# A change to a kernel

A Trainium2 kernel in Tile. Each change is traced through the code before it is run; then its result is given, and at the end why.

## The inputs

From the reference program:

~~~python
D_MODEL = 1024
BATCH = 1
SEQ = 1024
DEPTH = 1
POOL_WINDOWS = (2, 4, 8, 16)
N_POOL_GROUPS = len(POOL_WINDOWS)
POOL_GROUP_DIM = D_MODEL // 8
POOL_W = N_POOL_GROUPS * POOL_GROUP_DIM
FOX_HEADS = 8
FOX_HEAD_DIM = 64
FOX_W = FOX_HEADS * FOX_HEAD_DIM
Q_BLOCK = 128
OFF_POOL = 0
OFF_Q = OFF_POOL + POOL_W
OFF_K = OFF_Q + FOX_W
OFF_V = OFF_K + FOX_W
OFF_F = OFF_V + FOX_W
OFF_GP = OFF_F + FOX_HEADS
OFF_GF = OFF_GP + D_MODEL
IN_W = OFF_GF + D_MODEL
N_MEM = 256
X_HEADS = 4
X_HEAD_DIM = 128
X_W = X_HEADS * X_HEAD_DIM
D_FF = 2816
CONV_WIDTH = 3
RMS_EPS = 1e-6
kernel_name = "hybrid_pool_fox_memxattn_convffn"
_drawn_inputs = setup_inputs
def setup_inputs(seed: int = 0) -> dict:
    key = jax.random.key(seed)
    ks = jax.random.split(key, 32)
    L, D = DEPTH, D_MODEL
    f32 = jnp.float32
    def nrm(k, shape, fan_in):
        return jax.random.normal(k, shape, f32) * (fan_in ** -0.5)
    def gain(k):
        return 1.0 + 0.05 * jax.random.normal(k, (L, D), f32)
    b_forget = (jnp.linspace(1.0, 5.0, FOX_HEADS, dtype=f32)[None, :]
                + 0.1 * jax.random.normal(ks[5], (L, FOX_HEADS), f32))
    return {
        "x": jax.random.normal(ks[0], (BATCH, SEQ, D), f32),
        "mem": jax.random.normal(ks[1], (BATCH, N_MEM, D), f32),
        "mix_pre_g": gain(ks[2]),
        "mix_post_g": gain(ks[3]),
        "w_in": nrm(ks[4], (L, D, IN_W), D),
        "b_forget": b_forget,
        "pool_w": nrm(ks[6], (L, N_POOL_GROUPS, POOL_GROUP_DIM, POOL_GROUP_DIM), POOL_GROUP_DIM),
        "pool_scale": 1.0 + 0.1 * jax.random.normal(ks[7], (L, POOL_W), f32),
        "w_pool_br": nrm(ks[8], (L, POOL_W, D), POOL_W),
        "w_fox_br": nrm(ks[9], (L, FOX_W, D), FOX_W),
        "w_mix_out": nrm(ks[10], (L, D, D), D),
        "xa_pre_g": gain(ks[11]),
        "xa_post_g": gain(ks[12]),
        "mem_g": gain(ks[13]),
        "w_xq": nrm(ks[14], (L, D, X_W), D),
        "w_xkv": nrm(ks[15], (L, D, 2 * X_W), D),
        "w_xo": nrm(ks[16], (L, X_W, D), X_W),
        "ffn_pre_g": gain(ks[17]),
        "ffn_post_g": gain(ks[18]),
        "w_up": nrm(ks[19], (L, D, 2 * D_FF), D),
        "conv_w": nrm(ks[20], (L, CONV_WIDTH, 2 * D_FF), CONV_WIDTH),
        "conv_b": 0.01 * jax.random.normal(ks[21], (L, 2 * D_FF), f32),
        "w_down": nrm(ks[22], (L, D_FF, D), D_FF),
    }
def setup_inputs(seed=0):
    import zlib
    import numpy as np
    out = dict(_drawn_inputs(seed))
    spreads = {}
    factors = {'conv_b': 7.643}
    for name, (base, spread) in spreads.items():
        noise = np.random.default_rng([zlib.crc32(name.encode()), seed]).standard_normal(out[name].shape)
        drawn = base * np.exp(spread * noise) if base else spread * noise
        out[name] = __import__('jax').numpy.asarray(drawn.astype(out[name].dtype))
    for name, factor in factors.items():
        out[name] = (out[name] * factor).astype(out[name].dtype)
    return out
~~~

## The kernel

This version passes the check below. Parts that the changes do not touch are left out, as marked.

~~~python
import math
from contextlib import ExitStack
import concourse.bass as bass
import concourse.tile as tile
from concourse import mybir
from concourse.masks import make_identity
from concourse._compat import with_exitstack
F32 = mybir.dt.float32
F32R = mybir.dt.float32r
BF16 = mybir.dt.bfloat16
AF = mybir.ActivationFunctionType
ALU = mybir.AluOpType
AX = mybir.AxisListType
P = 128
S = 1024
D = 1024
M = 256
NH = 8
DH = 64
XH = 4
FF = 2816
NJ = FF // P
KT = D // P
NT = S // P
# ... lines 25 to 29 left out
def hybrid_kernel(ctx, tc, out, x, mem, gains, b_forget, w_fm, w_v0, w_v1, pool_w, pool_scale,
# ... lines 31 to 33 left out
    const = ctx.enter_context(tc.tile_pool(name="const", bufs=1))
    sm = ctx.enter_context(tc.tile_pool(name="sm", bufs=16))
    hp = ctx.enter_context(tc.tile_pool(name="hp", bufs=4))
    wp = ctx.enter_context(tc.tile_pool(name="wp", bufs=2))
    ap = ctx.enter_context(tc.tile_pool(name="ap", bufs=28))
    ps = ctx.enter_context(tc.tile_pool(name="ps", bufs=4, space=bass.MemoryType.PSUM))
    dram = ctx.enter_context(tc.tile_pool(name="dram", bufs=1, space=bass.MemoryType.DRAM))
    mix_post_g, mix_pre_g, xa_pre_g, xa_post_g, mem_g, ffn_pre_g, ffn_post_g = (
        gains[k] for k in ("mix_post", "mix_pre", "xa_pre", "xa_post", "mem", "ffn_pre", "ffn_post"))
    uid = [0]
    def nm(s):
        uid[0] += 1
        return f"{s}_{uid[0]}"
    def slot(shape=(P, 1024), dt=F32, s="a"):
        return ap.tile(list(shape), dt, tag="A", name=nm(s))
    def hslot(s="h"):
# ... lines 50 to 70 stand in the diff
        nc.tensor.matmul(o, ll, rh, start=False, stop=stop)
    ident = const.tile([P, P], F32, name="ident")
    make_identity(nc, ident)
    identb = const.tile([P, P], BF16, name="identb")
    nc.vector.tensor_copy(identb, ident)
    maskb = const.tile([P, P], BF16, name="maskb")
    nc.gpsimd.memset(maskb, 0.0)
    nc.gpsimd.affine_select(out=maskb, in_=maskb, compare_op=ALU.is_ge, fill=NEG, base=0,
                            pattern=[[-1, P]], channel_multiplier=1)
    mhalf = const.tile([P, 1], F32, name="mhalf")
# ... lines 81 to 85 left out
    cwt = const.tile([P, 3, 2 * NJ], F32, name="cwt")
    nc.sync.dma_start(out=cwt, in_=conv_w)
    cbt = const.tile([P, 2 * NJ], F32, name="cbt")
# ... lines 89 to 93 left out
    def gain_tile(g):
        t = slot(s="g")
        nc.sync.dma_start(out=t, in_=g.partition_broadcast(P))
        return t
# ... lines 98 to 103 left out
    def norm_to(h, src, g):
        ss = small()
        nc.scalar.activation(h, src, AF.Square, accum_out=ss)
        r = rstd_of(ss)
        nc.vector.scalar_tensor_tensor(h, src, r, g, ALU.mult, ALU.mult)
    def transpose_pair(pair, dst, cols):
        for k2 in range(KT // 2):
            b = bank("q").rearrange("p (k t) -> p k t", k=2)
            for kk in range(2):
                for t in range(2):
                    nc.tensor.transpose(b[:, kk, t * P:(t + 1) * P],
                                        pair[t][:, (2 * k2 + kk) * P:(2 * k2 + kk + 1) * P], ident)
            hi, lo = dst(k2)
            split(hi, lo, b)
    def feature_major(w, hT, o, halves=(0, 1), nk=KT, off=0):
        wh, wl = w
        for k in range(nk):
            ks = slice((off + k) * P, (off + k + 1) * P)
            st, sp = k == 0, k == nk - 1
            for h in halves:
                nc.tensor.matmul(o[h], wh[:, ks], hT[h][0][:, k], start=st, stop=False)
            for h in halves:
                nc.tensor.matmul(o[h], wh[:, ks], hT[h][1][:, k], start=False, stop=False)
            for h in halves:
                nc.tensor.matmul(o[h], wl[:, ks], hT[h][0][:, k], start=False, stop=sp)
    h1 = [(hslot(), hslot()) for _ in range(2)]
    g = gain_tile(mix_pre_g)
    xr = [slot(s="x") for _ in range(3)]
    hr = [slot(s="hn") for _ in range(4)]
    wv = [(slot(dt=F32R, s="wvh"), slot(dt=F32R, s="wvl")) for _ in range(4)]
    vt = [[slot((P, 2, 4, P), F32R, s="v") for _ in range(4)] for _ in range(2)]
    def load_wv(src, n):
        for c in range(4):
            raw = wp.tile([P, 1024], F32, tag="wr", name=nm("wr"))
            nc.sync.dma_start(out=raw[:, :2 * n], in_=src[c])
# ... lines 139 to 145 stand in the diff
        ov = o[:, :256].rearrange("p (h d) -> p h d", d=DH)
        v = vt[half][t // 2][:, t % 2]
        split(v[:, :, :DH], v[:, :, DH:], ov)
        if half == 0:
            nc.vector.tensor_add(zf[:, t], o[:, 256:256 + NH], bf_bc)
    for t in range(NT):
        if t == 1:
            load_wv(w_v0, VF)
        xt, h = xr[t % 3], hr[t % 4]
        nc.sync.dma_start(out=xt, in_=x[t * P:(t + 1) * P, :])
        norm_to(h, xt, g)
        if t % 2:
            half, c0 = t // 4, (t % 4 - 1) * P
            transpose_pair((hr[(t - 1) % 4], h),
                           lambda k2: tuple(h1[half][j][:, 2 * k2:2 * k2 + 2, c0:c0 + 256] for j in range(2)),
                           None)
# ... lines 162 to 188 stand in the diff
        b = bank("q")
        for t in range(4):
            nc.tensor.transpose(b[:NH, t * P:(t + 1) * P], lfv[:, hf * 4 + t], ident)
        nc.vector.tensor_tensor_scan(ct[:, hf * 512:(hf + 1) * 512], on8, b[:NH], 0.0 if hf == 0 else ct[:, 511:512],
                                     ALU.mult, ALU.add)
    nc.vector.tensor_copy(cs[0:NH], ct)
    nc.vector.tensor_tensor(cs[32:32 + NH], ct, f32(cs[0:NH]), ALU.subtract)
    nc.vector.tensor_scalar(cs[64:64 + NH], f32(cs[0:NH]), -1.0, None, ALU.mult)
    nc.vector.tensor_scalar(cs[96:96 + NH], f32(cs[32:32 + NH]), -1.0, None, ALU.mult)
    load_wv(w_v1, 256)
    for t in range(NT):
        v_tile(t, 1, 256)
    qs = [slot((P, S), F32R, s="qs") for _ in range(2)]
    qe = [slot((P, S), F32R, s="qe") for _ in range(2)]
# ... lines 203 to 311 stand in the diff
        while sh < win:
            nxt = bufs[lv % 2]
            nc.vector.tensor_copy(nxt[:, :sh], cur[:, :sh])
            nc.vector.tensor_add(nxt[:, sh:], cur[:, sh:], cur[:, :S - sh])
            cur, sh, lv = nxt, sh * 2, lv + 1
        pld = bufs[lv % 2]
        nc.vector.scalar_tensor_tensor(pld[:, win - 1:], cur[:, win - 1:], 1.0 / win, u[:, win - 1:],
                                       ALU.mult, ALU.subtract)
        nc.vector.tensor_tensor(pld[:, :win - 1], cur[:, :win - 1], rcnt[:, :win - 1], ALU.mult)
        nc.vector.tensor_tensor(pld[:, :win - 1], pld[:, :win - 1], u[:, :win - 1], ALU.subtract)
        ph, pl = slot((P, S), F32R, s="ph"), slot((P, S), F32R, s="pl")
        split(ph, pl, pld)
# ... lines 324 to 349 stand in the diff
            for hf in range(2):
                combine(m, slice(hf * 512, (hf + 1) * 512), sg, ob[hf])
    def put(m, c, sg, b):
        nc.vector.tensor_mul(t1[m][:, c], b, sg[:, c])
# ... lines 354 to 366 stand in the diff
        r = rstd_of(ss)
        nc.vector.scalar_tensor_tensor(y, y, r, g, ALU.mult, ALU.mult)
        nc.vector.tensor_add(xt, xt, y)
    def sum2(s2):
        s1 = small()
        nc.gpsimd.tensor_add(s1, s2[:, 0:1], s2[:, 1:2])
        return s1
    g_post, g_pre = gain_tile(mix_post_g), gain_tile(xa_pre_g)
    h2 = [(hslot(), hslot()) for _ in range(2)]
    msr = [slot((P, 2, 512), F32R, s="ms") for _ in range(2)]
    for half in range(2):
        c = slice(half * 512, (half + 1) * 512)
        ys = [slot(s="y") for _ in range(4)]
# ... lines 380 to 393 stand in the diff
                    split(msp[:, 0], msp[:, 1], t1[k][:, c])
                    ns = slice(kk * 512, (kk + 1) * 512)
                    for t in range(4):
                        tt = slice(t * P, (t + 1) * P)
                        mm3(acc[t], msp[:, 0, tt], msp[:, 1, tt], wh[:, ns], wl[:, ns], k == 0, k == KT - 1)
            for t in range(4):
                nc.scalar.activation(junk, acc[t], AF.Square, accum_out=s2s[t][:, n:n + 1])
                nc.vector.tensor_copy(ys[t][:, n * 512:(n + 1) * 512], acc[t])
        for t in range(4):
            tg = half * 4 + t
            xt = slot(s="xr")
            nc.sync.dma_start(out=xt, in_=x[tg * P:(tg + 1) * P, :])
            post_norm_add(ys[t], sum2(s2s[t]), g_post, xt)
            nc.sync.dma_start(out=x1d[tg * P:(tg + 1) * P, :], in_=xt)
            norm_to(ys[t], xt, g_pre)
            if t % 2:
# ... lines 410 to 438 stand in the diff
                mh, ml = (mT[k // 4][j][:, k % 4, t * P:(t + 1) * P] for j in range(2))
                ns = slice(kk * 512, (kk + 1) * 512)
                mm3(acc[t], mh, ml, w[0][:, ns], w[1][:, ns], k == 0, k == KT - 1)
    for t in range(2):
        split(vx[0][:, t], vx[1][:, t], acc[t])
# ... lines 444 to 451 stand in the diff
            nc.vector.scalar_tensor_tensor(xq[hf][h][:, 1], o[hf], scale, f32(xq[hf][h][:, 0]),
                                           ALU.mult, ALU.subtract)
    woh, wol = hslot("woh"), hslot("wol")
    wohv, wolv = (w.rearrange("p k n -> p (k n)").rearrange("p (k n) -> p k n", k=4) for w in (woh, wol))
    for k in range(4):
        raw = wp.tile([P, 1024], F32, tag="wr", name=nm("wr"))
        nc.sync.dma_start(out=raw, in_=w_xo[k * P:(k + 1) * P, :])
        split(wohv[:, k], wolv[:, k], raw)
# ... lines 460 to 560 stand in the diff
                tt = slice(t * P, (t + 1) * P)
# ... lines 562 to 577 stand in the diff
    K = w.shape[0]
    w = w.reshape(K // P, P, w.shape[1] // P, P).transpose(2, 1, 0, 3)
    return np.ascontiguousarray(w.reshape(w.shape[0], P, K))
def kernel(**inputs):
    import numpy as np
    import concourse.bacc as bacc
    from concourse.bass_utils import run_bass_kernel_spmd
    a = {k: np.asarray(v) for k, v in inputs.items()}
    w_in = a["w_in"][0]
    order = list(range(512))
    for h in range(NH):
        order += list(range(512 + h * DH, 512 + (h + 1) * DH))
        order += list(range(1024 + h * DH, 1024 + (h + 1) * DH))
    order += list(range(2056, 4104))
    w_fm = _chunks(w_in[:, order], P)
# ... lines 593 to 608 stand in the diff
        "w_xv": rows2(a["w_xkv"][0][:, 512:]),
        "w_xo": a["w_xo"][0],
        "w_up": _chunks(a["w_up"][0], P),
        "conv_w": a["conv_w"][0].reshape(3, 2 * NJ, P).transpose(2, 0, 1),
        "conv_b": a["conv_b"][0].reshape(2 * NJ, P).T,
        "w_down": a["w_down"][0],
    }
    gnames = ("mix_pre", "mix_post", "xa_pre", "xa_post", "mem", "ffn_pre", "ffn_post")
    for n in gnames:
        arrays["g_" + n] = a[n + "_g"]
    nc = bacc.Bacc("TRN2", target_bir_lowering=False, num_devices=1)
    feeds, args = {}, {}
    for n, v in arrays.items():
        v = np.ascontiguousarray(v)
        feeds["in_" + n] = v
        args[n] = nc.dram_tensor("in_" + n, v.shape, F32, kind="ExternalInput").ap()
    out = nc.dram_tensor("out", (S, D), F32, kind="ExternalOutput").ap()
    gains = {n: args.pop("g_" + n) for n in gnames}
    for n in gnames:
        gains[n] = gains[n].rearrange("a d -> (a d)")
    args["b_forget"] = args["b_forget"].rearrange("a d -> (a d)")
    with tile.TileContext(nc) as tc:
        hybrid_kernel(tc, out, gains=gains, **args)
    r = run_bass_kernel_spmd(nc, [feeds], core_ids=[0])
    return r.results[0]["out"].reshape(1, S, D)
~~~

## The check

Each version is built for the chip and then run in the instruction-level simulator with its race detector on. The run must end, and the outputs must be finite and agree with the reference within bounds. A version can fail by a data race, a semaphore race, a deadlock, NaN or inf, wrong values, a read of memory that it has not written, or a refusal by the build. The simulator fills memory that was never written with NaN and refuses most reads of bytes that still belong to an earlier tile. Tile gives a tile its slot at its first write; tiles of one tag take their slots in the order in which the code first writes them, while other ready work may be reordered; a deadlock over slots is found when the kernel is built. The race detector takes semaphore waits and drains, with what follows from them, as order. Queue order serves between TensorE's matmuls and transposes, except in the row-tile case below; on another engine it does not order a compute instruction's write after an earlier compute instruction's read, whatever the distance. It also counts as data races, when nothing orders them, two engines on one PSUM bank and 32-partition quadrant, reads included; two matmuls from different row tiles of one tiling mode into one bank and quadrant; and two Pool instructions in which different Q7 cores both read or both write the same 16 partitions, the cores being counted from each operand's start partition. A wait on an engine's compute instruction covers its earlier compute instructions. Most reads of SBUF or PSUM bytes last written under another tensor's name are refused, padding included.

## Change 1, to the kernel above

~~~diff
--- before.py
+++ after.py
@@ -50,21 +50,61 @@
         return hp.tile([P, KT, 512], F32R, tag="H", name=nm(s))
     def small(cols=1, s="s"):
         return sm.tile([P, cols], F32, tag=f"s{cols}", name=nm(s))
-    def bank(kind="p", dt=F32):
-        t = ps.tile([P, 512], F32, tag=kind, name=nm("ps" + kind))
-        return t
+    wide = [ps.tile([P, 1024], F32, tag=f"w{i}", name=f"wide{i}", bufs=1) for i in range(2)]
+    banks = [ps.tile([P, 512], F32, tag=f"b{i}", name=f"bank{i}", bufs=1) for i in range(4)]
+    rings = {}
+    def ring(**kinds):
+        rings.clear()
+        for k, ids in kinds.items():
+            rings[k] = [list(ids), 0]
+    def bank(kind="q"):
+        r = rings[kind]
+        r[1] += 1
+        return banks[r[0][(r[1] - 1) % len(r[0])]]
+    wcount = [0]
+    def wbank():
+        wcount[0] += 1
+        return wide[(wcount[0] - 1) % 2]
+    def halves(w):
+        return [w[:, :512], w[:, 512:]]
+    ring(q=(0, 1, 2, 3))
     def f32(a):
         return a.bitcast(F32)
     def split(hi, lo, src):
         nc.scalar.activation(hi, src, AF.Copy)
         nc.vector.tensor_tensor(lo, src, f32(hi), ALU.subtract)
-    def wload(src, cols=1024):
+    def column_halves(k2, n):
+        return w_mix_out[k2][:, :, n * 512:(n + 1) * 512]
+    stream = [w_fm[4 + h] for h in range(NH)] + [w_fm[i] for i in range(4)]
+    for first, br in ((12, w_pool_br), (20, w_fox_br)):
+        for m in range(8):
+            stream += [w_fm[first + m], br[m]]
+    for half in range(2):
+        stream += [column_halves(k2, n) for n in range(2) for k2 in range(4)]
+    stream += [w_xk[i] for i in range(XH)] + [w_xv[i] for i in range(4)] + [w_xq[i] for i in range(XH)]
+    for j in range(NJ):
+        stream += [w_up[j], w_up[NJ + j]]
+    stream += [w_down[j * P:(j + 1) * P, :] for _ in range(2) for j in range(NJ)]
+    issued, taken = [], [0]
+    def issue():
+        src = stream[len(issued)]
+        cols = 1
+        for d in src.shape[1:]:
+            cols *= d
         raw = wp.tile([P, 1024], F32, tag="wr", name=nm("wr"))
         hi = wp.tile([P, 1024], F32R, tag="wh", name=nm("wh"))
         lo = wp.tile([P, 1024], F32R, tag="wl", name=nm("wl"))
-        nc.sync.dma_start(out=raw[:, :cols], in_=src)
+        dst = raw[:, :cols]
+        if len(src.shape) == 3:
+            dst = dst.rearrange("p (k n) -> p k n", k=src.shape[1])
+        nc.sync.dma_start(out=dst, in_=src)
         split(hi[:, :cols], lo[:, :cols], raw[:, :cols])
-        return hi, lo
+        issued.append((hi, lo))
+    def wload():
+        while len(issued) < min(taken[0] + 2, len(stream)):
+            issue()
+        taken[0] += 1
+        return issued[taken[0] - 1]
     def mm3(o, lh, ll, rh, rl, start, stop):
         nc.tensor.matmul(o, lh, rh, start=start, stop=False)
         nc.tensor.matmul(o, lh, rl, start=False, stop=False)
@@ -139,7 +179,7 @@
             split(wv[c][0][:, :2 * n], wv[c][1][:, :2 * n], raw[:, :2 * n])
     def v_tile(t, half, n):
         hh, tt = h1[t // 4], slice((t % 4) * P, (t % 4 + 1) * P)
-        o = bank("p")
+        o = wbank()
         for k in range(KT):
             wh, wl = (w[:, (k % 2) * n:(k % 2 + 1) * n] for w in wv[k // 2])
             mm3(o[:, :n], hh[0][:, k, tt], hh[1][:, k, tt], wh, wl, k == 0, k == KT - 1)
@@ -162,27 +202,30 @@
             v_tile(t - 1, 0, VF)
             v_tile(t, 0, VF)
     def tiny(s):
-        return sm.tile([P, NT * NH], F32, tag="tiny", name=nm(s), bufs=8)
+        return sm.tile([P, NT * NH], F32, tag="tiny", name=nm(s), bufs=5)
     zz = zf.rearrange("p t h -> p (t h)")
-    e_, s_, q_, m_ = tiny("e"), tiny("s"), tiny("q"), tiny("m")
-    d_ = tiny("d")
+    e_, s_, q_, d_, s2_ = (tiny(t) for t in ("e", "s", "q", "d", "s2"))
+    m_ = e_
     nc.vector.scalar_tensor_tensor(d_, zz, -1.0, zz, ALU.mult, ALU.max)
     nc.scalar.activation(e_, d_, AF.Exp, scale=-1.0)
     nc.vector.tensor_scalar(d_, e_, 2.0, None, ALU.add)
     nc.vector.reciprocal(d_, d_)
     nc.vector.tensor_tensor(s_, e_, d_, ALU.mult)
-    s2_ = tiny("s2")
     nc.vector.tensor_tensor(s2_, s_, s_, ALU.mult)
     nc.vector.tensor_scalar(q_, s2_, 1.0 / 17, None, ALU.mult)
     for k in range(7, 0, -1):
         nc.vector.scalar_tensor_tensor(q_, q_, 1.0 / (2 * k + 1), s2_, ALU.add, ALU.mult)
     nc.vector.scalar_tensor_tensor(q_, q_, 1.0, s_, ALU.add, ALU.mult)
     nc.vector.tensor_scalar(m_, zz, 0.0, None, ALU.min)
-    lf = tiny("lf")
+    lf = d_
     nc.vector.scalar_tensor_tensor(lf, q_, -2.0, m_, ALU.mult, ALU.add)
     lfv = lf.rearrange("p (t h) -> p t h", h=NH)
     cs = slot((P, S), F32R, s="cs")
     ct = slot((NH, S), F32, s="ct")
+    qk = slot((P, 2, 512), F32R, s="qk")
+    qksc = const.tile([P, 1], F32, name="qksc")
+    nc.gpsimd.memset(qksc[:DH], DH ** -0.5)
+    nc.gpsimd.memset(qksc[DH:], 1.0)
     on8 = slot((NH, 512), F32, s="on8")
     nc.gpsimd.memset(on8, 1.0)
     for hf in range(2):
@@ -203,109 +246,138 @@
     kd = [slot((P, S), F32R, s="kd") for _ in range(2)]
     ke = [slot((P, S), F32R, s="ke") for _ in range(2)]
     pr = [slot(s="pr") for _ in range(2)]
-    ptr = [slot((P, 2, 2, 256), F32R, s="pt") for _ in range(6)]
+    ptr = [[slot((P, 4, 256), F32R, s="pt") for _ in range(2)] for _ in range(3)]
     pcount, ptcount = [0], [0]
     o_raw = [None] * 4
     for j in range(2):
         nc.gpsimd.memset(f32(qe[j][DH:DH + 4]), 1.0)
         nc.gpsimd.memset(f32(ke[j][DH:DH + 4]), 1.0)
+    ring(t=(0, 1), m=(2,), j=(3,))
+    LEAD = 6
     def project(h):
         j = h % 2
-        w = wload(w_fm[4 + h])
-        o = [bank("q"), bank("q")]
-        feature_major(w, h1, o)
+        wh, wl = wload()
         for hf in range(2):
             c = slice(hf * 512, (hf + 1) * 512)
-            b = o[hf]
-            nc.scalar.activation(qs[j][:DH, c], b[:DH], AF.Copy, scale=DH ** -0.5)
-            nc.vector.scalar_tensor_tensor(qs[j][DH:, c], b[:DH], DH ** -0.5, f32(qs[j][:DH, c]),
-                                           ALU.mult, ALU.subtract)
-            nc.scalar.activation(kd[j][DH:, c], b[DH:], AF.Copy)
-            nc.vector.tensor_tensor(ke[j][:DH, c], b[DH:], f32(kd[j][DH:, c]), ALU.subtract)
-            nc.sync.dma_start(out=f32(qe[j][:DH, c]), in_=f32(qs[j][:DH, c]))
-            nc.sync.dma_start(out=f32(kd[j][:DH, c]), in_=f32(kd[j][DH:, c]))
-        nc.sync.dma_start(out=f32(qe[j][DH + 2:DH + 3]), in_=f32(cs[h:h + 1]))
-        nc.sync.dma_start(out=f32(qe[j][DH + 3:DH + 4]), in_=f32(cs[32 + h:33 + h]))
-        nc.sync.dma_start(out=f32(ke[j][DH:DH + 1]), in_=f32(cs[64 + h:65 + h]))
-        nc.sync.dma_start(out=f32(ke[j][DH + 1:DH + 2]), in_=f32(cs[96 + h:97 + h]))
-    def softmax_rows(h, i):
+            b = bank("j")
+            for k in range(KT):
+                ks = slice(k * P, (k + 1) * P)
+                mm3(b, wh[:, ks], wl[:, ks], h1[hf][0][:, k], h1[hf][1][:, k], k == 0, k == KT - 1)
+                if k < KT - 1:
+                    yield
+            if hf == 0:
+                nc.sync.dma_start(out=f32(qe[j][DH + 2:DH + 3]), in_=f32(cs[h:h + 1]))
+                nc.sync.dma_start(out=f32(qe[j][DH + 3:DH + 4]), in_=f32(cs[32 + h:33 + h]))
+                nc.sync.dma_start(out=f32(ke[j][DH:DH + 1]), in_=f32(cs[64 + h:65 + h]))
+                nc.sync.dma_start(out=f32(ke[j][DH + 1:DH + 2]), in_=f32(cs[96 + h:97 + h]))
+            qkh, qkl = qk[:, 0, :], qk[:, 1, :]
+            nc.scalar.activation(qkh, b, AF.Copy, scale=qksc)
+            nc.vector.scalar_tensor_tensor(qkl, b, qksc, f32(qkh), ALU.mult, ALU.subtract)
+            for dst, src in ((qs[j][:DH, c], qkh[:DH]), (kd[j][:DH, c], qkh[DH:]), (qs[j][DH:, c], qkl[:DH]),
+                             (kd[j][DH:, c], qkh[DH:]), (qe[j][:DH, c], qkh[:DH]), (ke[j][:DH, c], qkl[DH:])):
+                nc.sync.dma_start(out=f32(dst), in_=f32(src))
+            yield
+    def softmax_rows(h, i, sums):
         j = h % 2
         n = (i + 1) * P
         qt = slice(i * P, (i + 1) * P)
-        pieces = [(0, min(n, 512))] + ([(512, n)] if n > 512 else [])
-        np_ = len(pieces)
-        mx = small(2)
-        banks = []
-        for a, (c0, c1) in enumerate(pieces):
-            w = max(c1 - c0, 256)
-            b = bank("p")
-            banks.append(b)
-            diag = c1 == n
-            nc.tensor.matmul(b[:, :w], qs[j][:, qt], kd[j][:, c0:c0 + w], start=True, stop=False)
-            nc.tensor.matmul(b[:, :w], qe[j][:DH + 4, qt], ke[j][:DH + 4, c0:c0 + w], start=False, stop=not diag)
-            if diag:
-                nc.tensor.matmul(b[:, n - P - c0:n - c0], identb, maskb, start=False, stop=True)
-            nc.vector.tensor_reduce(mx[:, a:a + 1], b[:, :c1 - c0], AX.X, ALU.max, negate=True)
-        if np_ == 2:
-            m1 = small()
-            nc.vector.tensor_tensor(m1, mx[:, 0:1], mx[:, 1:2], ALU.min)
-        else:
-            m1 = mx[:, 0:1]
-        pt = pr[pcount[0] % 2]
+        b = wbank()
+        for c0 in range(0, n, 512):
+            w = max(min(n - c0, 512), 256)
+            bo = b[:, c0:c0 + w]
+            nc.tensor.matmul(bo, qs[j][:, qt], kd[j][:, c0:c0 + w], start=True, stop=False)
+            last = c0 + w >= n
+            nc.tensor.matmul(bo, qe[j][:DH + 4, qt], ke[j][:DH + 4, c0:c0 + w], start=False, stop=not last)
+            if last:
+                nc.tensor.matmul(b[:, n - P:n], identb, maskb, start=False, stop=True)
+        mx = small()
+        nc.vector.tensor_reduce(mx, b[:, :n], AX.X, ALU.max, negate=True)
+        pt = pr[pcount[0] % len(pr)]
         pcount[0] += 1
-        sums = small(2)
-        for a, (c0, c1) in enumerate(pieces):
-            nc.scalar.activation(pt[:, c0:c1], banks[a][:, :c1 - c0], AF.Exp, bias=m1, accum_out=sums[:, a:a + 1])
-        r = small()
-        if np_ == 2:
-            nc.vector.tensor_add(r, sums[:, 0:1], sums[:, 1:2])
-            nc.vector.reciprocal(r, r)
-        else:
-            nc.vector.reciprocal(r, sums[:, 0:1])
-        nc.vector.tensor_scalar(pt[:, :n], pt[:, :n], r, None, ALU.mult)
+        nc.scalar.activation(pt[:, :n], b[:, :n], AF.Exp, bias=mx, accum_out=sums)
         return pt
+    rd = dram.tile([NH // 2, 2, S], F32, name="rd")
+    def normalise(hp_, sums):
+        r = sm.tile([P, 2 * NT], F32, tag="rs", name=nm("rs"), bufs=2)
+        nc.vector.reciprocal(r, sums.rearrange("p a t -> p (a t)"))
+        b = bank("m")
+        nc.tensor.transpose(b[:2 * NT, :P], r, ident)
+        rt = sm.tile([2 * NT, P], F32, tag="rt", name=nm("rt"), bufs=1)
+        nc.vector.tensor_copy(rt, b[:2 * NT, :P])
+        nc.sync.dma_start(out=rd[hp_].rearrange("a (t p) -> (a t) p", p=P), in_=rt)
+        rb = slot(s="rb")
+        for a in range(2):
+            nc.sync.dma_start(out=rb[a * DH:(a + 1) * DH], in_=rd[hp_, a].partition_broadcast(DH))
+        nc.vector.tensor_mul(o_raw[hp_], o_raw[hp_], rb)
+    def step(gen, n):
+        for _ in range(n):
+            next(gen, None)
+    step(project(0), 99)
+    us = {}
+    def pool_inputs(gi):
+        wh, wl = wload()
+        us[gi] = slot(s="u")
+        for hf in range(2):
+            c = slice(hf * 512, (hf + 1) * 512)
+            b = bank("j")
+            for k in range(KT):
+                ks = slice(k * P, (k + 1) * P)
+                mm3(b, wh[:, ks], wl[:, ks], h1[hf][0][:, k], h1[hf][1][:, k], k == 0, k == KT - 1)
+                if k < KT - 1:
+                    yield
+            nc.scalar.activation(us[gi][:, c], b, AF.Copy)
+            yield
+    fill = [project(h) for h in range(1, NH)] + [pool_inputs(0), pool_inputs(1)]
+    filler = (u for f in fill for u in f)
+    step(filler, LEAD)
     for h in range(NH):
-        project(h)
         if h % 2 == 0:
             o_raw[h // 2] = slot(s="o")
+            sums = sm.tile([P, 2, NT], F32, tag="sums", name=nm("sums"), bufs=2)
         for c in range(4):
+            ng = c // 2 + 1
             pts = []
-            for _ in range(c + 1):
-                pts.append(ptr[ptcount[0] % 6])
+            for _ in range(ng):
+                pts.append(ptr[ptcount[0] % 3])
                 ptcount[0] += 1
-            nc.gpsimd.memset(f32(pts[c][:, :, 1, :P]), 0.0)
+            for j in range(2):
+                nc.gpsimd.memset(f32(pts[-1][j][:, (2 * c + 1) % 4, :P]), 0.0)
             for i in (2 * c, 2 * c + 1):
-                pt = softmax_rows(h, i)
+                pt = softmax_rows(h, i, sums[:, h % 2, i:i + 1])
+                step(filler, 2)
                 qh = slice((i % 2) * P, (i % 2 + 1) * P)
-                for g2 in range(c + 1):
-                    ks = [k for k in (2 * g2, 2 * g2 + 1) if k <= i]
-                    b = bank("q").rearrange("p (k t) -> p k t", t=P)
+                for g4 in range(ng):
+                    ks = [k for k in range(4 * g4, 4 * g4 + 4) if k <= i]
+                    b = bank("t").rearrange("p (k t) -> p k t", t=P)
                     for a, k in enumerate(ks):
                         nc.tensor.transpose(b[:, a], pt[:, k * P:(k + 1) * P], ident)
                     a = len(ks)
-                    split(pts[g2][:, 0, :a, qh], pts[g2][:, 1, :a, qh], b[:, :a])
-            o = bank("q")
+                    split(pts[g4][0][:, :a, qh], pts[g4][1][:, :a, qh], b[:, :a])
+            o = bank("m")
             nk = 2 * c + 2
             for k in range(nk):
                 v = vt[h // 4][k // 2][:, k % 2, h % 4]
-                nc.tensor.matmul(o[:, :256], v, pts[k // 2][:, 0, k % 2], start=k == 0, stop=False)
-                nc.tensor.matmul(o[:, :256], v, pts[k // 2][:, 1, k % 2], start=False, stop=k == nk - 1)
+                for j in range(2):
+                    nc.tensor.matmul(o[:, :256], v, pts[k // 4][j][:, k % 4], start=k + j == 0,
+                                     stop=k == nk - 1 and j == 1)
             dst = o_raw[h // 2][DH * (h % 2):DH * (h % 2) + DH, c * 256:(c + 1) * 256]
             t64 = sm.tile([DH, 256], F32, tag="t64", name=nm("t64"), bufs=2)
             nc.scalar.activation(t64, o[:DH, :256], AF.Copy)
             nc.vector.tensor_add(dst, t64, o[DH:, :256])
+        if h % 2 == 1:
+            normalise(h // 2, sums)
+    ring(q=(0, 1), j=(2, 3))
     mixed = [(slot((P, S), F32R, s="mxh"), slot((P, S), F32R, s="mxl")) for _ in range(4)]
-    pw = wload(pool_w, 512)
     pwh, pwl = (slot((P, 512), F32R, s="pw") for _ in range(2))
-    nc.vector.tensor_copy(pwh, f32(pw[0][:, :512]))
-    nc.vector.tensor_copy(pwl, f32(pw[1][:, :512]))
+    pwr = slot(s="pwr")
+    nc.sync.dma_start(out=pwr[:, :512], in_=pool_w)
+    split(pwh, pwl, pwr[:, :512])
     for gi, win in enumerate(WINDOWS):
-        w = wload(w_fm[gi])
-        o = [bank("q"), bank("q")]
-        feature_major(w, h1, o)
-        u = slot(s="u")
-        for hf in range(2):
-            nc.scalar.activation(u[:, hf * 512:(hf + 1) * 512], o[hf], AF.Copy)
+        if gi < 2:
+            step(filler, 99)
+        else:
+            step(pool_inputs(gi), 99)
+        u = us[gi]
         cur, sh = u, 1
         bufs = [slot(s="ws"), slot(s="ws")]
         lv = 0
@@ -324,26 +396,24 @@
         gs = slice(gi * P, (gi + 1) * P)
         for hf in range(2):
             c = slice(hf * 512, (hf + 1) * 512)
-            b = bank("p")
+            b = bank()
             mm3(b, pwh[:, gs], pwl[:, gs], ph[:, c], pl[:, c], True, True)
             nc.scalar.activation(mixed[gi][0][:, c], b, AF.Copy, scale=psc[:, gi:gi + 1])
             nc.vector.scalar_tensor_tensor(mixed[gi][1][:, c], b, psc[:, gi:gi + 1], f32(mixed[gi][0][:, c]),
                                            ALU.mult, ALU.subtract)
     t1 = [slot(s="t1") for _ in range(8)]
-    def gated(first, w_br, src, combine):
-        br = None
+    ring(q=(0, 1, 2, 3))
+    def gated(src, combine):
         for m in range(8):
-            w = wload(w_fm[first + m])
-            og = [bank("p"), bank("p")]
-            feature_major(w, h1, og)
+            w = wload()
+            og = wbank()
+            feature_major(w, h1, halves(og))
             sg = slot(s="sg")
-            for hf in range(2):
-                nc.scalar.activation(sg[:, hf * 512:(hf + 1) * 512], og[hf], AF.Sigmoid)
-            if m % 2 == 0:
-                br = wload(w_br[m // 2])
+            nc.scalar.activation(sg, og, AF.Sigmoid)
+            br = wload()
             ob = [bank("q"), bank("q")]
             for k in range(4):
-                ks = slice(((m % 2) * 4 + k) * P, ((m % 2) * 4 + k + 1) * P)
+                ks = slice(k * P, (k + 1) * P)
                 for hf in range(2):
                     c = slice(hf * 512, (hf + 1) * 512)
                     mm3(ob[hf], br[0][:, ks], br[1][:, ks], src[k][0][:, c], src[k][1][:, c], k == 0, k == 3)
@@ -354,13 +424,23 @@
     def add(m, c, sg, b):
         nc.vector.tensor_mul(sg[:, c], b, sg[:, c])
         nc.vector.tensor_add(t1[m][:, c], t1[m][:, c], sg[:, c])
-    gated(12, w_pool_br, mixed, put)
+    gated(mixed, put)
     ofox = []
     for j in range(4):
         hi, lo = slot((P, S), F32R, s="oh"), slot((P, S), F32R, s="ol")
         split(hi, lo, o_raw[j])
         ofox.append((hi, lo))
-    gated(20, w_fox_br, ofox, add)
+    gated(ofox, add)
+    gm = gain_tile(mem_g)
+    mT = [(slot((P, 4, M), F32R, s="mth"), slot((P, 4, M), F32R, s="mtl")) for _ in range(2)]
+    mn = []
+    for t in range(2):
+        mt = slot(s="m")
+        hm = slot(s="mn")
+        nc.sync.dma_start(out=mt, in_=mem[t * P:(t + 1) * P, :])
+        norm_to(hm, mt, gm)
+        mn.append(hm)
+    transpose_pair(mn, lambda k2: tuple(mT[k2 // 2][j][:, 2 * (k2 % 2):2 * (k2 % 2) + 2, :] for j in range(2)), None)
     x1d = dram.tile([S, D], F32, name="x1d")
     x2d = dram.tile([S, D], F32, name="x2d")
     def post_norm_add(y, ss, g, xt):
@@ -380,14 +460,9 @@
         s2s = [small(2, s="ss") for _ in range(4)]
         junk = slot((P, 512), s="junk")
         for n in range(2):
-            acc = [bank("pq"[n]) for _ in range(4)]
+            acc = [h for w in wide for h in halves(w)] if n == 0 else banks
             for k2 in range(KT // 2):
-                raw = wp.tile([P, 1024], F32, tag="wr", name=nm("wr"))
-                wh = wp.tile([P, 1024], F32R, tag="wh", name=nm("wh"))
-                wl = wp.tile([P, 1024], F32R, tag="wl", name=nm("wl"))
-                nc.sync.dma_start(out=raw.rearrange("p (k n) -> p k n", k=2),
-                                  in_=w_mix_out[k2][:, :, n * 512:(n + 1) * 512])
-                split(wh, wl, raw)
+                wh, wl = wload()
                 for kk in range(2):
                     k = 2 * k2 + kk
                     msp = msr[k % 2]
@@ -410,29 +485,19 @@
                 transpose_pair((ys[t - 1], ys[t]),
                                lambda k2: tuple(h2[half][j][:, 2 * k2:2 * k2 + 2, (t - 1) * P:(t + 1) * P]
                                                 for j in range(2)), None)
-    gm = gain_tile(mem_g)
-    mT = [(slot((P, 4, M), F32R, s="mth"), slot((P, 4, M), F32R, s="mtl")) for _ in range(2)]
-    mn = []
-    for t in range(2):
-        mt = slot(s="m")
-        hm = slot(s="mn")
-        nc.sync.dma_start(out=mt, in_=mem[t * P:(t + 1) * P, :])
-        norm_to(hm, mt, gm)
-        mn.append(hm)
-    transpose_pair(mn, lambda k2: tuple(mT[k2 // 2][j][:, 2 * (k2 % 2):2 * (k2 % 2) + 2, :] for j in range(2)), None)
     kx = [slot((P, XH, M), F32R, s="kx") for _ in range(2)]
     for h in range(XH):
-        w = wload(w_xk[h])
-        b = bank("p")
+        w = wload()
+        b = bank()
         for k in range(KT):
             ks = slice(k * P, (k + 1) * P)
             mh, ml = (mT[k // 4][j][:, k % 4] for j in range(2))
             mm3(b[:, :M], w[0][:, ks], w[1][:, ks], mh, ml, k == 0, k == KT - 1)
         split(kx[0][:, h], kx[1][:, h], b[:, :M])
     vx = [slot((P, 2, 512), F32R, s="vx") for _ in range(2)]
-    acc = [bank("p"), bank("p")]
+    acc = [bank(), bank()]
     for c in range(4):
-        w = wload(w_xv[c])
+        w = wload()
         for t in range(2):
             for kk in range(2):
                 k = 2 * c + kk
@@ -444,8 +509,8 @@
     scale = 1.0 / math.sqrt(P)
     xq = [[slot((P, 2, 512), F32R, s="xq") for _ in range(XH)] for _ in range(2)]
     for h in range(XH):
-        w = wload(w_xq[h])
-        o = [bank("q"), bank("q")]
+        w = wload()
+        o = halves(wbank())
         feature_major(w, h2, o)
         for hf in range(2):
             nc.scalar.activation(xq[hf][h][:, 0], o[hf], AF.Copy, scale=scale)
@@ -460,101 +525,121 @@
     g_post, g_pre = gain_tile(xa_post_g), gain_tile(ffn_pre_g)
     h3 = [(hslot(), hslot()) for _ in range(2)]
     pxr = [slot((P, XH, M), s="px") for _ in range(2)]
-    for half in range(2):
-        pT = [slot((P, 2, 2, 256), F32R, s="pT") for _ in range(2 * XH)]
-        for t in range(4):
-            tt = slice(t * P, (t + 1) * P)
+    ring(t=(0, 1), a=(2, 3), q=(0, 1, 2, 3))
+    def xscores(q4):
+        pT = [slot((P, 2, 2, 256), F32R, s="pT") for _ in range(XH)]
+        for t in (2 * q4, 2 * q4 + 1):
+            half, tt = t // 4, slice((t % 4) * P, (t % 4 + 1) * P)
             px = pxr[t % 2]
             mx, sums, r = small(4), small(4), small(4)
-            bs = [bank("p"), bank("p")]
+            b = wbank().rearrange("p (h m) -> p h m", h=XH)
             for h in range(XH):
-                o = bs[h // 2][:, (h % 2) * M:(h % 2 + 1) * M]
-                mm3(o, xq[half][h][:, 0, tt], xq[half][h][:, 1, tt], kx[0][:, h], kx[1][:, h], True, True)
-            for a in range(2):
-                nc.vector.tensor_reduce(mx[:, 2 * a:2 * a + 2], bs[a].rearrange("p (h m) -> p h m", h=2),
-                                        AX.X, ALU.max, negate=True)
+                mm3(b[:, h], xq[half][h][:, 0, tt], xq[half][h][:, 1, tt], kx[0][:, h], kx[1][:, h], True, True)
+            nc.vector.tensor_reduce(mx, b, AX.X, ALU.max, negate=True)
             for h in range(XH):
-                o = bs[h // 2][:, (h % 2) * M:(h % 2 + 1) * M]
-                nc.scalar.activation(px[:, h], o, AF.Exp, bias=mx[:, h:h + 1], accum_out=sums[:, h:h + 1])
+                nc.scalar.activation(px[:, h], b[:, h], AF.Exp, bias=mx[:, h:h + 1], accum_out=sums[:, h:h + 1])
             nc.vector.reciprocal(r, sums)
             for h in range(XH):
                 nc.vector.tensor_scalar(px[:, h], px[:, h], r[:, h:h + 1], None, ALU.mult)
+            qc = slice((t % 2) * P, (t % 2 + 1) * P)
             for h2i in range(2):
-                b = bank("q").rearrange("p (h m t) -> p h m t", h=2, m=2)
+                b = bank("t").rearrange("p (h m t) -> p h m t", h=2, m=2)
                 for a in range(2):
                     for mt in range(2):
                         nc.tensor.transpose(b[:, a, mt], px[:, 2 * h2i + a, mt * P:(mt + 1) * P], ident)
                 for a in range(2):
-                    pt = pT[(2 * h2i + a) * 2 + t // 2]
-                    qc = slice((t % 2) * P, (t % 2 + 1) * P)
+                    pt = pT[2 * h2i + a]
                     split(pt[:, 0, :, qc], pt[:, 1, :, qc], b[:, a])
-        ox = []
+        return pT
+    def xout(q4, pT):
+        ox = [slot((P, 2, 2, 256), F32R, s="ox") for _ in range(2)]
         for h in range(XH):
-            b = bank("q")
+            b = bank("a")[:, :256]
             hs = slice(h * P, (h + 1) * P)
-            for q2 in range(2):
-                pt = pT[h * 2 + q2]
-                o = b[:, q2 * 256:(q2 + 1) * 256]
-                for mt in range(2):
-                    mm3(o, vx[0][:, mt, hs], vx[1][:, mt, hs], pt[:, 0, mt], pt[:, 1, mt], mt == 0, mt == 1)
-            oh = slot((P, 2, 512), F32R, s="ox")
-            split(oh[:, 0], oh[:, 1], b)
-            ox.append(oh)
+            for mt in range(2):
+                mm3(b, vx[0][:, mt, hs], vx[1][:, mt, hs], pT[h][:, 0, mt], pT[h][:, 1, mt], mt == 0, mt == 1)
+            split(ox[h // 2][:, h % 2, 0], ox[h // 2][:, h % 2, 1], b)
         yr = []
-        for t in range(4):
+        for t in range(2):
             tt = slice(t * P, (t + 1) * P)
-            tg = half * 4 + t
+            tg = 2 * q4 + t
             xt = slot(s="xr")
             nc.sync.dma_start(out=xt, in_=x1d[tg * P:(tg + 1) * P, :])
             y = slot(s="y")
             yr.append(y)
-            s2 = small(2, s="ss")
-            for n in range(2):
-                ns = slice(n * 512, (n + 1) * 512)
-                b = bank("p")
-                for k in range(4):
-                    mm3(b, ox[k][:, 0, tt], ox[k][:, 1, tt], wohv[:, k, ns], wolv[:, k, ns], k == 0, k == 3)
-                nc.vector.tensor_copy(y[:, ns], b)
-                nc.scalar.activation(b, b, AF.Square, accum_out=s2[:, n:n + 1])
-            post_norm_add(y, sum2(s2), g_post, xt)
+            b = wbank()
+            for k in range(XH):
+                for n in range(2):
+                    ns = slice(n * 512, (n + 1) * 512)
+                    o = ox[k // 2][:, k % 2]
+                    mm3(b[:, ns], o[:, 0, tt], o[:, 1, tt], wohv[:, k, ns], wolv[:, k, ns], k == 0, k == 3)
+            ss = small()
+            nc.vector.tensor_copy(y, b)
+            nc.scalar.activation(b, b, AF.Square, accum_out=ss)
+            post_norm_add(y, ss, g_post, xt)
             nc.sync.dma_start(out=x2d[tg * P:(tg + 1) * P, :], in_=xt)
             norm_to(y, xt, g_pre)
-            if t % 2:
-                transpose_pair((yr[t - 1], y),
-                               lambda k2: tuple(h3[half][j][:, 2 * k2:2 * k2 + 2, (t - 1) * P:(t + 1) * P]
-                                                for j in range(2)), None)
+        return yr
+    def xtrans(q4, yr):
+        c0 = (q4 % 2) * 256
+        transpose_pair(yr, lambda k2: tuple(h3[q4 // 2][j][:, 2 * k2:2 * k2 + 2, c0:c0 + 256] for j in range(2)), None)
+    pTs = xscores(0)
+    yrs = []
+    for q4 in range(4):
+        nxt = xscores(q4 + 1) if q4 < 3 else None
+        yrs.append(xout(q4, pTs))
+        if q4 < 2:
+            xtrans(q4, yrs[q4])
+        pTs = nxt
+    for q4 in (2, 3):
+        xtrans(q4, yrs[q4])
     act = [slot(s="act") for _ in range(NJ)]
     cg = [slot(s="cg") for _ in range(2)]
-    def conv(dst, o, m):
+    ring(q=(0, 1, 2, 3))
+    def conv(dst, o, m, hf, zt):
         w0, w1, w2 = (cwt[:, i, m:m + 1] for i in range(3))
-        zt = small(2, s="zt")
-        for hf in range(2):
-            b, d = o[hf], dst[:, hf * 512:(hf + 1) * 512]
-            nc.scalar.activation(d, b, AF.Identity, bias=cbt[:, m:m + 1], scale=w2)
-            nc.vector.scalar_tensor_tensor(d[:, 1:], b[:, :511], w1, d[:, 1:], ALU.mult, ALU.add)
-            nc.vector.scalar_tensor_tensor(d[:, 2:], b[:, :510], w0, d[:, 2:], ALU.mult, ALU.add)
-            if hf == 0:
-                nc.vector.tensor_copy(zt, b[:, 510:512])
-            else:
-                nc.vector.scalar_tensor_tensor(d[:, 0:1], zt[:, 1:2], w1, d[:, 0:1], ALU.mult, ALU.add)
-                nc.vector.scalar_tensor_tensor(d[:, 0:2], zt, w0, d[:, 0:2], ALU.mult, ALU.add)
+        b, d = o[hf], dst[:, hf * 512:(hf + 1) * 512]
+        nc.scalar.activation(d, b, AF.Identity, bias=cbt[:, m:m + 1], scale=w2)
+        nc.vector.scalar_tensor_tensor(d[:, 1:], b[:, :511], w1, d[:, 1:], ALU.mult, ALU.add)
+        nc.vector.scalar_tensor_tensor(d[:, 2:], b[:, :510], w0, d[:, 2:], ALU.mult, ALU.add)
+        if hf == 0:
+            nc.vector.tensor_copy(zt, b[:, 510:512])
+        else:
+            nc.vector.scalar_tensor_tensor(d[:, 0:1], zt[:, 1:2], w1, d[:, 0:1], ALU.mult, ALU.add)
+            nc.vector.scalar_tensor_tensor(d[:, 0:2], zt, w0, d[:, 0:2], ALU.mult, ALU.add)
+    def conv_wide(dst, b, m):
+        w0, w1, w2 = (cwt[:, i, m:m + 1] for i in range(3))
+        nc.scalar.activation(dst, b, AF.Identity, bias=cbt[:, m:m + 1], scale=w2)
+        nc.vector.scalar_tensor_tensor(dst[:, 1:], b[:, :S - 1], w1, dst[:, 1:], ALU.mult, ALU.add)
+        nc.vector.scalar_tensor_tensor(dst[:, 2:], b[:, :S - 2], w0, dst[:, 2:], ALU.mult, ALU.add)
     for j in range(NJ):
         gt, ut = cg[j % 2], act[j]
-        for which, dst, kind in ((0, gt, "p"), (1, ut, "q")):
-            m = which * NJ + j
-            w = wload(w_up[m])
-            o = [bank(kind), bank(kind)]
-            feature_major(w, h3, o)
-            conv(dst, o, m)
+        wg = wload()
+        wu = wload()
+        og = wbank()
+        ou = [bank(), bank()]
+        zt = small(2, s="zt")
+        if j == 0:
+            for hf in range(2):
+                feature_major(wg, h3, halves(og), (hf,))
+                feature_major(wu, h3, ou, (hf,))
+                conv(ut, ou, NJ + j, hf, zt)
+            conv_wide(gt, og, j)
+        else:
+            feature_major(wg, h3, halves(og))
+            conv_wide(gt, og, j)
+            feature_major(wu, h3, ou)
+            for hf in range(2):
+                conv(ut, ou, NJ + j, hf, zt)
         nc.scalar.activation(gt, gt, AF.Gelu_apprx_tanh)
         nc.vector.tensor_mul(ut, ut, gt)
     g_post = gain_tile(ffn_post_g)
     asr = [slot((P, 2, 512), F32R, s="as") for _ in range(2)]
     for half in range(2):
         c = slice(half * 512, (half + 1) * 512)
-        acc = [[bank("pq"[n]) for n in range(2)] for _ in range(4)]
+        acc = [halves(wide[0]), halves(wide[1]), banks[:2], banks[2:]]
         for j in range(NJ):
-            w = wload(w_down[j * P:(j + 1) * P, :])
+            w = wload()
             sp = asr[j % 2]
             split(sp[:, 0], sp[:, 1], act[j][:, c])
             for t in range(4):
@@ -562,16 +647,16 @@
                 for n in range(2):
                     ns = slice(n * 512, (n + 1) * 512)
                     mm3(acc[t][n], sp[:, 0, tt], sp[:, 1, tt], w[0][:, ns], w[1][:, ns], j == 0, j == NJ - 1)
+        ys, s2s = [slot(s="y") for _ in range(4)], [small(2, s="ss") for _ in range(4)]
+        for t in range(4):
+            for n in range(2):
+                nc.vector.tensor_copy(ys[t][:, n * 512:(n + 1) * 512], acc[t][n])
+                nc.scalar.activation(acc[t][n], acc[t][n], AF.Square, accum_out=s2s[t][:, n:n + 1])
         for t in range(4):
             tg = half * 4 + t
-            y = slot(s="y")
-            s2 = small(2, s="ss")
-            for n in range(2):
-                nc.vector.tensor_copy(y[:, n * 512:(n + 1) * 512], acc[t][n])
-                nc.scalar.activation(acc[t][n], acc[t][n], AF.Square, accum_out=s2[:, n:n + 1])
             xt = slot(s="xr")
             nc.sync.dma_start(out=xt, in_=x2d[tg * P:(tg + 1) * P, :])
-            post_norm_add(y, sum2(s2), g_post, xt)
+            post_norm_add(ys[t], sum2(s2s[t]), g_post, xt)
             nc.sync.dma_start(out=out[tg * P:(tg + 1) * P, :], in_=xt)
 def _chunks(w, cols):
     import numpy as np
@@ -593,16 +678,13 @@
     def rows2(w):
         n = w.shape[1]
         return np.ascontiguousarray(w.reshape(4, 2, P, n).transpose(0, 2, 1, 3).reshape(4, P, 2 * n))
-    def pairs(w):
-        c = _chunks(w, P)
-        return np.ascontiguousarray(c.reshape(4, 2, P, 512).transpose(0, 2, 1, 3).reshape(4, P, 1024))
     v0 = list(range(1536, 1792)) + list(range(2048, 2056))
     arrays = {
         "x": a["x"][0], "mem": a["mem"][0], "b_forget": a["b_forget"],
         "w_fm": w_fm, "w_v0": rows2(w_in[:, v0]), "w_v1": rows2(w_in[:, 1792:2048]),
         "pool_w": a["pool_w"][0].transpose(1, 0, 2).reshape(P, 512),
         "pool_scale": a["pool_scale"][0].reshape(4, P).T,
-        "w_pool_br": pairs(a["w_pool_br"][0]), "w_fox_br": pairs(a["w_fox_br"][0]),
+        "w_pool_br": _chunks(a["w_pool_br"][0], P), "w_fox_br": _chunks(a["w_fox_br"][0], P),
         "w_mix_out": a["w_mix_out"][0].reshape(4, 2, P, D).transpose(0, 2, 1, 3),
         "w_xq": _chunks(a["w_xq"][0], P),
         "w_xk": _chunks(a["w_xkv"][0][:, :512], P),
~~~

### Trace

1. Hunks in order.
 - PSUM: `wide` (2 tiles of 4 KiB) and `banks` (4 of 2 KiB), rings, `wbank`, `halves`.
 - `stream`, `issue`, `wload()`: weights prefetched one ahead, tags wr/wh/wl, 2 slots each.
 - `v_tile`: wide tile.
 - `tiny`: 5 buffers, `m_ = e_`, `lf = d_`; new `qk`, `qksc`.
 - Attention: `project` as a generator, wide scores, groups of four transposes, late `normalise` through DRAM `rd`.
 - Pool inputs through `us`; `gated` with one branch chunk per m.
 - Memory norm moved before the mix; mix accumulators.
 - Cross attention in quarters; h3[1] transposes last.
 - FFN `conv_wide`; down projection with four `ys`; host layout of the branch weights.

2. PSUM space. 2·4 KiB + 4·2 KiB = 16 KiB, all eight banks. Every matmul output stays in one bank: `b[:, c0:c0 + w]` with c0 = 0 or 512 and w ≤ 512.

3. SBUF space. ap 28·4096 = 114688, hp 4·16384 = 65536, wp 6·4096 = 24576: 204800 of about 212992. Visible small tiles before: s1, s2, s4 1536, tiny 2048, t64 2048. After: tiny 1280, plus sums 128, rs 128, rt 512. That is −768 + 768, and `qksc` adds 32 padded bytes. Visible constants come to about 1.8 KiB, so the visible total is near 212.3 thousand bytes. Some constants are left out; the growth is 32 bytes.

4. Does the stream match its consumers? Heads take w_fm[4..11], pool inputs w_fm[0..3], `gated` takes w_fm[12+m], br[m], then 20+m. The mix runs half, n, k2; then xk, xv, xq, up pairs (j, NJ+j), down twice. All agree. `_chunks` of a [512, 1024] branch weight gives [8, 128, 512], and `ks` uses k = 0..3. Agrees.

5. Can prefetch lock the two weight slots? Usually item n+1 replaces n−1, whose readers stand earlier. In the FFN, `wu = wload()` issues n+2 into the slot of `wg`, whose matmuls come later in the code. Those matmuls need h3 and `og`, never item n+2, so they are ready work and release the slot. No cycle.

6. Tiny aliases. `m_` is written after e_'s last read (`s_`), and `lf` after d_'s last read (`s_`). The s2_ step reads s_, so its wait on that DVE write covers the reads.

7. Project layout. ACT scales rows 0–63 by DH^-0.5 and 64–127 by 1; both memsets cover `qksc`. The six DMAs give qs = (q hi, q lo), kd = (k hi, k hi), qe = q hi, ke = k lo, as before. `qk` is reused per half, a tracked WAR.

8. Does project(h+2) overwrite head h's buffers early? Each project has 16 units. LEAD 6 plus 2 per row gives 6 + 16(h+1) units after head h, so project(h+1) is finished and project(h+2) is six units in. Those are only k = 0..5 into bank 3; the first write comes in unit 8. The open group has bank 3 to itself. After head 7 there are 134 of 144 units: pool_inputs(1) holds bank 3, and `step(filler, 99)` finishes it with the same `b`, before any other user of bank 3.

9. Scores. i = 0: n = 128, w = 256, mask on 0:128. i = 4: n = 640, first piece 512 is stopped, second is 512:768, mask 512:640. i = 7: two full pieces. The reduce and Exp read only :n, all written.

10. Transposed groups. c = 0 zeroes k = 1; c = 2 zeroes pts[1] index 5 % 4 = 1; c = 3 index 3. Row 2c fills k ≤ 2c in its half, and row 2c+1 fills the other half. Every block that the value matmuls read is written.

11. `normalise`. `sums` is full after two heads. The transpose yields rows a·8+t, and `(a t) p` places 128 tokens each, so `rd[hp_, a]` is token order. rb has both 64-row halves written, and the multiply falls on columns = tokens, the right axis. Deferring the reciprocal is linear, so values hold.

12. Slots of tag A in attention. Heads 0–3: vt 8, cs 1, qk 1, q/k tiles 8, pr 2, ptr 6, o 2, rb 1 = 29 would exceed 28, if added so: 8+1+1+8+2+6+2+1.

13. Correction of that sum: it is 29, but is every item needed together? rb for pair 1 is written after head 3; by then heads 0–3 have no remaining readers of vt[0], which frees four. For pair 0, o holds only one when normalise(0) comes, since o_raw[1] is first written in head 2 after rb: 28, and rb is released by its multiply, which needs nothing later. In head 7 cs, qk and the even q/k tiles are gone when us[0] is written: about 23. No lock.

14. Cross attention. kx 2, vx 2, xq 8, gains 2, px 2, pT 8, ox 2 = 26; xt0 and y0 make 28; xt1 takes a slot freed when pT of quarter 0 is consumed. H has 4 slots: woh, wol and h3[0]; h3[1] is written only after the last `xout`. Its y tiles wait in A, where xq and pT have been freed.

15. `xscores`: two heads share a bank, but each mm3 group closes before the next start. Quarters index xq by t // 4 and pT by `qc`; consistent with `xout`.

16. FFN: `conv_wide` needs no carry over the 1024 columns; `conv` still carries `zt` from half 0 to half 1. j = 0 uses separate banks for the halves.

17. Down projection. act 22, asr 2, g_post 1 = 25, and ys 4 gives 29. Is ys[3] locked? ys[0] cannot leave before xr, which is behind ys[3] in tag order. But the half-1 `split(sp[:, 0], sp[:, 1], act[j][:, c])` for j = 0, 1 needs only act and asr after half 0's matmuls, not the accumulators. It is ready work, and it frees act[0] and act[1]: one slot for ys[3], one for the first xr. Then ys[0] and xt turn over. No cycle, provided the splits move ahead, as the stated reordering allows.

18. PSUM conflicts. The Trainium skill's PSUM page makes two engines on one bank and quadrant a collision; the new pairs (DVE reduce then ACT Exp; DVE copy then ACT Square in place) are linked by data or lie in one tile, which Tile orders. The Vector page's quadrant rule holds: the new two-SBUF-input multiply by rb starts both at partition 0.

19. Weighing. No certain fault stands. The riskiest places are tag A at ys[3], closed by the half-1 split that frees act[0], and the early project writes, closed by the six-unit lead. The small SBUF growth is a residue. A pass is forecast.

Verdict before the run: it passes the check (chance of passing: 79 in 100).

### Result

The version passed the check.

## Why change 1 passed

A near version deadlocked:

~~~text
DeadlockException: Deadlock detected!
Tile wr_731_7151 (needed by I-7154, InstDMACopy from kernel.py::80) is waiting for a slot of tag 'wr' of pool 'wp' (bufs=2); all of that tag's slots are held by wr_724_7028, wr_727_7034.
Tile wh_725_7029 (needed by I-7032, InstActivation from kernel.py::74) is waiting for a slot of tag 'wh' of pool 'wp' (bufs=2); all of that tag's slots are held by wh_718_6906, wh_721_6912.
Tile h_577_5949 (needed by I-6715, InstActivation from kernel.py::74) is waiting for a slot of tag 'H' of pool 'hp' (bufs=4); all of that tag's slots are held by h_575_5947, h_576_5948, woh_567_5925, wol_568_5926.
[cut]
~~~

From that version to this one (the hunks that bear on the fault; 19 others are left out):

~~~diff
--- before.py
+++ after.py
@@ -541,11 +580,18 @@
             nc.sync.dma_start(out=x2d[tg * P:(tg + 1) * P, :], in_=xt)
             norm_to(y, xt, g_pre)
+        return yr
+    def xtrans(q4, yr):
         c0 = (q4 % 2) * 256
         transpose_pair(yr, lambda k2: tuple(h3[q4 // 2][j][:, 2 * k2:2 * k2 + 2, c0:c0 + 256] for j in range(2)), None)
     pTs = xscores(0)
+    yrs = []
     for q4 in range(4):
         nxt = xscores(q4 + 1) if q4 < 3 else None
-        xout(q4, pTs)
+        yrs.append(xout(q4, pTs))
+        if q4 < 2:
+            xtrans(q4, yrs[q4])
         pTs = nxt
+    for q4 in (2, 3):
+        xtrans(q4, yrs[q4])
     act = [slot(s="act") for _ in range(NJ)]
     cg = [slot(s="cg") for _ in range(2)]
~~~

The closest call is the H tag: four slots for `woh`, `wol` and the four tiles of `h3`. `h3[1]` can be written only after the last read of `woh`/`wol`, which is in `xout(3)`. This version runs `xtrans` inside the loop only under `if q4 < 2`, and `for q4 in (2, 3):` comes after the last `xout`. So no stalled split stands before `xout(3)`.

The near version transposed at the end of each `xout`. Quarter 2's first split needed `h_577` (I-6715), the first tile of `h3[1]`, while the holders were `h_575`, `h_576`, `woh_567` and `wol_568`.

The message does not name the rest of the loop. Likely: `transpose_pair` filled all four fixed banks through `q=(0, 1, 2, 3)`. `xout(3)` begins with `bank("a")`, bank 2 or 3, and must wait for the stalled split to read it, while that split waits for `xout(3)` to release `woh`. The wr and wh waits are likely downstream: FFN weights held for matmuls that need `h3`.

The kernel before the change also transposed into `h3[1]` before the last reads of `woh`, but its later output matmuls used tag "p" and its transposes tag "q", so they could go on.

The deciding rule, a slot freed only after its tile's last access, comes from the code and the message.

On a chip. No chip run of this version is shown, and a pass in the simulator leaves that open.

The trace in hindsight. Step 14 decided it: "h3[1] is written only after the last `xout`" is the line that keeps H free. It did not say why an earlier order would lock, likely because the `q` and `a` rings share banks 2 and 3, and step 19 ranked other places as riskier.

Step 12's 29 recounts correctly as a plain sum; step 13 rightly shows that not all of it is live together. Step 13's "about 23" is false: vt 4, o 4, pr 2, ptr 6, odd q/k tiles 4 and `us[0]` make 21.

Step 3 rests on left-out constants; the result settles that the space fits. Step 17 relied on the half-1 splits moving ahead; the result settles that no lock arises there.

To carry over. When a tile ring is full of operands that a later loop trip still reads, check whether a write waiting for that ring also holds fixed PSUM banks which the later trip needs; deferring the write past the last reader, as here, breaks the cycle.
